# A change to a kernel

A Trainium2 kernel in Tile. Each change is traced through the code before it is run; then its result is given, and at the end why.

## The inputs

From the reference program:

~~~python
D_MODEL = 1024
BATCH = 1
SEQ = 256
DEPTH = 2
HEAD_DIM = 64
N_HEADS_TOTAL = D_MODEL // HEAD_DIM
N_HEADS_FOX = N_HEADS_TOTAL // 2
N_HEADS_SB = N_HEADS_TOTAL - N_HEADS_FOX
N_HEADS_SWA = N_HEADS_TOTAL
N_KV_SWA = max(1, N_HEADS_SWA // 8)
WINDOW = 128
Q_BLOCK = 128
ROPE_THETA = 500000.0
ROPE_DIM = HEAD_DIM // 4
D_FF = ((8 * D_MODEL // 3 + 127) // 128) * 128
N_EXPERTS = 8
TOP_K = 2
D_FF_EXPERT = 7 * D_MODEL // 2
D_PLE = 256
LN_EPS = 1e-5
N_EVEN = (DEPTH + 1) // 2
N_ODD = DEPTH // 2
DEEPNORM_ALPHA = (2.0 * DEPTH) ** 0.25
DEEPNORM_BETA = (8.0 * DEPTH) ** -0.25
FOX_W = N_HEADS_FOX * HEAD_DIM
SB_W = N_HEADS_SB * HEAD_DIM
AB_IN = 3 * FOX_W + N_HEADS_FOX + 3 * SB_W
AB_SPLITS = [FOX_W, 2 * FOX_W, 3 * FOX_W, 3 * FOX_W + N_HEADS_FOX,
             3 * FOX_W + N_HEADS_FOX + SB_W, 3 * FOX_W + N_HEADS_FOX + 2 * SB_W]
SWA_IN = (N_HEADS_SWA + 2 * N_KV_SWA) * HEAD_DIM
kernel_name = 'fox_stickbreak_swa_sink_moe_deepnorm_ple'
def setup_inputs(seed: int = 0) -> dict:
    key = jax.random.key(seed)
    ks = jax.random.split(key, 20)
    nrm = lambda k, shape, s: jax.random.normal(k, shape, F32) * s
    return {
        'x': nrm(ks[0], (BATCH, SEQ, D_MODEL), 1.0),
        'p': nrm(ks[1], (DEPTH, BATCH, SEQ, D_PLE), 1.0),
        'ln_mix_g': 1.0 + nrm(ks[2], (DEPTH, D_MODEL), 0.02),
        'ln_mix_b': nrm(ks[3], (DEPTH, D_MODEL), 0.02),
        'ln_ffn_g': 1.0 + nrm(ks[4], (DEPTH, D_MODEL), 0.02),
        'ln_ffn_b': nrm(ks[5], (DEPTH, D_MODEL), 0.02),
        'ab_w_in': nrm(ks[6], (N_EVEN, D_MODEL, AB_IN), D_MODEL ** -0.5),
        'ab_b_f': jax.random.uniform(ks[7], (N_EVEN, N_HEADS_FOX), F32, 1.0, 5.0),
        'ab_w_out': nrm(ks[8], (N_EVEN, FOX_W + SB_W, D_MODEL), (FOX_W + SB_W) ** -0.5 * DEEPNORM_BETA),
        'c_w_qkv': nrm(ks[9], (N_ODD, D_MODEL, SWA_IN), D_MODEL ** -0.5),
        'c_sinks': nrm(ks[10], (N_ODD, N_HEADS_SWA), 1.0),
        'c_w_out': nrm(ks[11], (N_ODD, N_HEADS_SWA * HEAD_DIM, D_MODEL), (N_HEADS_SWA * HEAD_DIM) ** -0.5 * DEEPNORM_BETA),
        'ffn_w_gate_up': nrm(ks[12], (N_EVEN, D_MODEL, 2 * D_FF), D_MODEL ** -0.5),
        'ffn_w_down': nrm(ks[13], (N_EVEN, D_FF, D_MODEL), D_FF ** -0.5 * DEEPNORM_BETA),
        'router_w': nrm(ks[14], (N_ODD, D_MODEL, N_EXPERTS), D_MODEL ** -0.5),
        'router_b': nrm(ks[15], (N_ODD, N_EXPERTS), 0.01),
        'moe_w_gate_up': nrm(ks[16], (N_ODD, N_EXPERTS, D_MODEL, 2 * D_FF_EXPERT), D_MODEL ** -0.5),
        'moe_w_down': nrm(ks[17], (N_ODD, N_EXPERTS, D_FF_EXPERT, D_MODEL), D_FF_EXPERT ** -0.5 * DEEPNORM_BETA),
        'ple_w_gate': nrm(ks[18], (DEPTH, D_MODEL, D_MODEL), D_MODEL ** -0.5),
        'ple_w_proj': nrm(ks[19], (DEPTH, D_PLE, D_MODEL), D_PLE ** -0.5 * 0.5),
    }
def setup_inputs(seed=0):
    import zlib
    import numpy as np
    out = dict(_drawn_inputs(seed))
    spreads = {}
    factors = {'c_sinks': 6.513, 'router_b': 7.297}
    for name, (base, spread) in spreads.items():
        noise = np.random.default_rng([zlib.crc32(name.encode()), seed]).standard_normal(out[name].shape)
        drawn = base * np.exp(spread * noise) if base else spread * noise
        out[name] = __import__('jax').numpy.asarray(drawn.astype(out[name].dtype))
    for name, factor in factors.items():
        out[name] = (out[name] * factor).astype(out[name].dtype)
    return out
~~~

## The kernel

This version passes the check below. Parts that the changes do not touch are left out, as marked.

~~~python
# ... lines 1 to 3 stand in the diff
import concourse.tile as tile
from concourse import mybir
from concourse._compat import with_exitstack
F32 = mybir.dt.float32
F32R = mybir.dt.float32r
BF16 = mybir.dt.bfloat16
I32 = mybir.dt.int32
AF = mybir.ActivationFunctionType
ALU = mybir.AluOpType
AX = mybir.AxisListType
P = 128
S = 256
D = 1024
NB = S // P
DFF = 2816
NE = 8
# ... lines 20 to 23 left out
EPS = 1e-5
# ... lines 25 to 28 left out
def shape_constants():
# ... lines 30 to 43 left out
    for b in range(NB):
        ang = ((b * P + i).astype(np.float32)[:, None] * inv[None, :]).astype(np.float32)
        co, si = np.cos(ang), np.sin(ang)
        c[:, C_ROPE + 32 * b:C_ROPE + 32 * (b + 1)] = np.concatenate([co, co, -si, si], axis=1)
    c[:, C_E8:C_E8 + 8] = (i % 32)[:, None] == np.arange(8)[None, :]
    e = np.arange(NE)
    c[0:8, C_RC:C_RC + 8] = np.eye(8)
    c[:, C_LT:C_LT + 64] = (e[None, :] < e[:, None]).reshape(-1)
    return c
@with_exitstack
def trunk(ctx: ExitStack, tc: tile.TileContext, cst, x, p, ln_mix_g, ln_mix_b, ln_ffn_g, ln_ffn_b, ab_w_in,
# ... lines 55 to 61 stand in the diff
    big = ctx.enter_context(pool("big"))
    rawp = ctx.enter_context(pool("rawp", reuse_waits="tile"))
    psA = ctx.enter_context(pool("psA", 4, space=bass.MemoryType.PSUM))
    psM = ctx.enter_context(pool("psM", 4, space=bass.MemoryType.PSUM))
    sm = ctx.enter_context(pool("sm"))
    HLW = 1024
    TMB = 1
    RB = 8
    TURNS = "2p3p4p5p6ppp107"
    LOOK, LOOKD = 2, 1
    KT = 3
# ... lines 73 to 81 stand in the diff
    def mis():
        return psM.tile([P, 512], F32, tag="mis", name="mis")
    def small(cols, name, bufs=2, dt=F32):
        return sm.tile([P, cols], dt, tag=name, name=name, bufs=bufs)
    def xtile():
        return big.tile([P, D], F32, tag="x", name="x", bufs=2)
    A.preload_act_table_set("natural_log_exp_and_others")
    c = cp.tile([P, C_ATT], F32, name="c")
    A.dma_start(c[:, :P], cst[:, :P])
    xs = [xtile() for _ in range(NB)]
    def load_x(b):
        for n in range(2):
            nc.sync.dma_start(xs[b][:, 512 * n:512 * (n + 1)], x[0, b * P:(b + 1) * P, 512 * n:512 * (n + 1)])
    w_first = [rawp.tile([P, 2048], F32, tag="raw", name="raw", bufs=7) for _ in range(2)]
# ... lines 96 to 99 left out
    load_first(0)
    nc.sync.dma_start(xs[0][:, 512:], x[0, 0:P, 512:])
    for k in range(1, 4):
        load_first(k)
    load_first(4, 4)
    ident = c[:, C_ID:C_ID + P]
    rw = cp.tile([P, 8, NE], F32, name="rw")
    identR = cp.tile([P, P], F32R, name="identR")
    triB = cp.tile([P, P], BF16, name="triB")
    onesB = cp.tile([P, P], BF16, name="onesB")
    V.memset(onesB, 1.0)
# ... lines 111 to 118 stand in the diff
        with after(afterL):
            return h, (eng or V).tensor_tensor(dstL, src, dstH, op=ALU.subtract)
    def rawtile(dt=F32):
        return rawp.tile([P, 2048], dt, tag="raw", name="raw", bufs=7)
    def gemm(hl, lhs, nk, w, col0, width, accs, seg=4, kh=2, korder=None, loaded=None, raws=None):
        segs = []
        k0 = 0
        while k0 < nk:
            n = min(4, nk - k0) if nk - k0 > seg else nk - k0
            segs.append((k0, n))
            k0 += n
        for k0, kn in segs:
            parts = {}
            for r0 in range(k0, k0 + kn, 4):
                rn = min(4, k0 + kn - r0)
                if raws:
                    raw = raws[r0 // 4]
                else:
                    raw = rawtile()
                    d0 = korder[r0] if korder else r0
                    nc.sync.dma_start(
                        raw[:, :rn * width].rearrange("p (k n) -> p k n", n=width),
                        w[d0 * P:(d0 + rn) * P, col0:col0 + width].rearrange("(k p) n -> p k n", p=P))
                step = 1 if raws and r0 == 0 else kh
                for s in range(0, rn, step):
                    m = min(step, rn - s)
                    H = hl.tile([P, HLW], F32R, tag="H", name="H")
                    L = hl.tile([P, HLW], F32R, tag="L", name="L")
                    split(H[:, :m * width], L[:, :m * width], raw[:, s * width:(s + m) * width])
                    for i in range(m):
                        parts[r0 + s + i] = (H[:, i * width:(i + 1) * width], L[:, i * width:(i + 1) * width])
            for b in range(NB):
# ... lines 151 to 153 left out
                for k in range(k0, k0 + kn):
                    H, L = parts[k]
                    for j, (a, W) in enumerate(((0, H), (0, L), (1, H))):
                        T.matmul(accs[b][:, :width], lhs(b, a, k), W,
                                 start=(k == 0 and j == 0), stop=(k == nk - 1 and j == 2))
    def gemm_full(hl, lhs, nk, w, seg=8, kh=2, korder=None):
        accs = [[None, None] for _ in range(NB)]
        for n in range(2):
            ac = [acc() for _ in range(NB)]
            gemm(hl, lhs, nk, w, 512 * n, 512, ac, seg, kh, korder)
            for b in range(NB):
                accs[b][n] = ac[b]
        return accs
    turned = [None]
    def tr4(src, n=4):
        ps = mis()
        for i in range(n):
            turned[0] = T.transpose(ps[:, i * P:(i + 1) * P], src[:, i * P:(i + 1) * P], ident)
        return ps
    def xTtile():
        return big.tile([P, 2, 8, P], F32R, tag="xT", name="xT", bufs=2)
    def tsplit(src, dst, n=8):
        for c0 in range(0, n, 4):
            m = min(4, n - c0)
            ps = tr4(src[:, c0 * P:(c0 + m) * P], m)
            pv = ps[:, :m * P].rearrange("p (k t) -> p k t", t=P)
            last = split(dst[:, 0, c0:c0 + m, :], dst[:, 1, c0:c0 + m, :], pv)
        return last
    def lhs_tok(tiles):
        return lambda b, a, k: tiles[b][:, a, k, :]
    def lnp(g_ap, b_ap):
        g = big.tile([P, D], F32, tag="lng", name="lng", bufs=1)
        bt = big.tile([P, D], F32, tag="lnb", name="lnb", bufs=1)
        nc.sync.dma_start(g, g_ap.broadcast_to([P, D]))
        nc.sync.dma_start(bt, b_ap.broadcast_to([P, D]))
        return g, bt
    def ln(z, o, g, bt, st=None):
        if st is None:
            st = small(12, "st")
            for n in range(2):
                V.bn_stats(st[:, 6 * n:6 * (n + 1)], z[:, 512 * n:512 * (n + 1)])
        mv = small(2, "mv")
        V.bn_aggr(mv, st)
        ve = small(1, "ve")
        V.tensor_scalar(ve, mv[:, 1:2], EPS, None, op0=ALU.add)
        rs = small(1, "rs")
        G.tensor_tensor(rs, ve, mhalf, op=ALU.pow)
        for n in range(2):
            sl = slice(512 * n, 512 * (n + 1))
            V.scalar_tensor_tensor(o[:, sl], z[:, sl], mv[:, 0:1], g[:, sl], op0=ALU.subtract, op1=ALU.mult)
            last = V.scalar_tensor_tensor(o[:, sl], o[:, sl], rs, bt[:, sl], op0=ALU.mult, op1=ALU.add)
        return last
    def resid_ln(b, xo, accs, g, bt):
        st = small(12, "st")
        for n in range(2):
            z = xo[:, 512 * n:512 * (n + 1)]
            V.scalar_tensor_tensor(z, z, ALPHA, accs[n], op0=ALU.mult, op1=ALU.add)
            V.bn_stats(st[:, 6 * n:6 * (n + 1)], z)
        ln(xo, xo, g, bt, st)
        return xo
    mhalf = cp.tile([P, 1], F32, name="mhalf")
    V.memset(mhalf, -0.5)
    def to_xT(tiles):
        r = []
        for b in range(NB):
            t = xTtile()
            tsplit(tiles[b], t)
            r.append(t)
        return r
    def p_prep(layer, hl, pt, pT, HL=None):
        for b in range(NB):
            nc.sync.dma_start(pt[b], p[layer, 0, b * P:(b + 1) * P, :])
            tsplit(pt[b], pT[b], 2)
        w = ple_w_proj[layer].rearrange("(k p) n -> p k n", p=P)
        raw = rawtile()
        nc.sync.dma_start(raw.rearrange("p (k n) -> p k n", n=D), w)
        if HL is None:
            HL = [[hl.tile([P, HLW], F32R, tag=tag, name=tag) for tag in "HL"] for k in range(2)]
        for k in range(2):
            split(*HL[k], raw[:, D * k:D * (k + 1)])
        return pT, HL
    def p_part(prep, b, n, ac):
        pT, HL = prep
        for k in range(2):
            for j, (a, w) in enumerate(((0, 0), (0, 1), (1, 0))):
                T.matmul(ac, pT[b][:, a, k, :], HL[k][w][:, 512 * n:512 * (n + 1)],
                         start=(k == 0 and j == 0), stop=(k == 1 and j == 2))
        return ac
    def p_proj(layer, hl, pt, pT):
        prep = p_prep(layer, hl, pt, pT)
        accs = [[None, None] for _ in range(NB)]
        for n in range(2):
            for b in range(NB):
                accs[b][n] = p_part(prep, b, n, acc())
# ... lines 248 to 252 left out
    def ple_out(b, xt, accs, pp, wp, dst, tag="sg"):
        for n in range(2):
            sl = slice(512 * n, 512 * (n + 1))
            sg = wp.tile([P, 512], F32, tag=tag, name="sg", bufs=2)
# ... lines 257 to 297 left out
    xT = [xTtile()]
# ... lines 299 to 311 left out
    with pool("hl0", 5, side="right") as hl, ExitStack() as es0:
# ... lines 313 to 364 left out
        def sb_b(t, r2):
            ws = []
            for ps, sp in r2:
                kw = dict(start=False, stop=True, skip_group_check=True)
# ... lines 369 to 376 left out
            po = r2[0][0]
# ... lines 378 to 395 left out
        def fox_b(t, r2):
            ws = [soft_b(ps, e, at) for ps, e in r2]
            po = r2[0][0]
# ... lines 399 to 424 left out
        A.activation(t1, t1, AF.Exp, scale=-1.0)
        A.activation(t1, t1, AF.Ln, bias=1.0)
        lf = at.tile([P, NB, 8], F32, name="lf")
        V.scalar_tensor_tensor(lf, fa, 0.0, t1, op0=ALU.min, op1=ALU.subtract)
        lfr = at.tile([P, NB, P], F32, tag="rh", name="lfr", bufs=2)
        G.memset(lfr, 0.0)
        for i, sg in enumerate((-1.0, -1.0, 1.0, 1.0)):
# ... lines 432 to 457 left out
        g, bt = lnp(ln_mix_g[0:1, :], ln_mix_b[0:1, :])
# ... lines 459 to 462 left out
        with pool("ff", 1, reuse_waits="tile") as ff:
            xT = to_xT(xs)
# ... lines 465 to 467 left out
            for f0 in range(0, DFF, 512):
# ... lines 469 to 473 left out
                hT = ff.tile([P, 2, 4, S], F32R, tag="hT", name="hT", bufs=6)
# ... lines 475 to 480 left out
            g, bt = lnp(ln_ffn_g[0:1, :], ln_ffn_b[0:1, :])
            accs = gemm_full(hl, lambda b, a, k: hTs[k // 4][:, a, k % 4, b * P:(b + 1) * P], DFF // P,
                             ffn_w_down[0])
            pt = ff.tile([P, NB, 256], F32, tag="hT", name="pt", bufs=6)
            pT = ff.tile([P, NB, 2, 2, P], F32R, tag="hT", name="pT", bufs=6)
            pacc = p_proj(0, hl, [pt[:, b] for b in range(NB)], [pT[:, b] for b in range(NB)])
            xs = [resid_ln(b, xs[b], accs[b], g, bt) for b in range(NB)]
        with pool("pl", 1, reuse_waits="tile") as pl:
            xT = to_xT(xs)
            pp = pl.tile([P, NB, D], F32, name="pp")
# ... lines 491 to 494 left out
        with pool("at1", 1, reuse_waits="tile") as at:
            xT = to_xT(xs)
# ... lines 497 to 542 left out
            def swa_b(t, r2):
                ws = [soft_b(ps, e, at) for ps, e in r2]
                po = r2[0][0]
# ... lines 546 to 562 left out
            g, bt = lnp(ln_mix_g[1:2, :], ln_mix_b[1:2, :])
# ... lines 564 to 566 left out
        moe = ctx.enter_context(pool("moe", 1, reuse_waits="tile"))
        pm_first = [moe.tile([P, 2, P], F32, tag="pm%d" % b, name="pm", bufs=2) for b in range(NB)]
    hl = ctx.enter_context(pool("hl1", HLB, side="right", reuse_waits="tile"))
    ring = ctx.enter_context(pool("ring", 1, side="right", reuse_waits="tile")) if RB else None
    turn = [0]
    def ringtile(dt=F32):
        i = TURNS[turn[0] % len(TURNS)]
        turn[0] += 1
        if i != "p":
            return ring.tile([P, 2048], dt, tag="raw" + i, name="raw", bufs=1)
        return rawtile(dt)
    [ring.tile([P, 2048], F32, tag="raw%d" % i, name="raw", bufs=1) for i in range(RB)]
    iota = c[:, C_IOTA:C_IOTA + P]
    lt = c[:, C_LT:C_LT + 64].rearrange("p (j i) -> p j i", i=NE)
    mask = cp.tile([P, NB, NE], F32, name="mask")
    maskB = cp.tile([P, NB, NE], BF16, name="maskB")
    order = cp.tile([P, NB, NE], F32, name="order")
    gate = cp.tile([P, NB, NE], F32, name="gate")
    rank = cp.tile([P, NB, NE], F32, name="rank")
# ... lines 586 to 588 left out
    first = [acc() for _ in range(2)]
    def place_first(b):
        return V.tensor_scalar(pm_first[b][:, 0, :], iota, rank[:, b, 0:1], mask[:, b, 0:1], op0=ALU.is_equal, op1=ALU.mult)
    def gather_first(b):
        for k in range(8):
            T.matmul(first[k // 4][:, (k % 4) * P:(k % 4 + 1) * P], xs[b][:, k * P:(k + 1) * P], pm_first[b][:, 0, :],
                     start=(b == 0 and k % 4 == 0), stop=(b == NB - 1), skip_group_check=True)
    made = [None]
    def wsplit(src, n, *after, eng=None):
        H = hl.tile([P, HLW], F32R, tag="H", name="H")[:, :n]
        L = hl.tile([P, HLW], F32R, tag="L", name="L")[:, :n]
        made[0] = split(H, L, src, *after, eng=eng)
        return H, L
    cols = [slice(FQ * q, min(FQ * (q + 1), FE)) for q in range(4)]
    chunks = [(c_.stop - c_.start) // P for c_ in cols]
    def fetch_(dst, src):
        with after(queued[0]):
            queued[0] = nc.sync.dma_start(dst, src)
    queued = [None]
    def load_gu(dst, e, q, k, s=slice(0, 2)):
# ... lines 609 to 611 left out
    for i, tag in AHEAD:
        if tag == "raw":
            t = ringtile()
        elif tag == "HL":
            t = [hl.tile([P, HLW], F32, tag=g, name="raw0") for g in "HL"]
        elif tag == "lng":
            t = [big.tile([P, D], F32, tag=g, name="raw0", bufs=1) for g in ("lng", "lnb")]
        elif tag == "xlo":
            t = [moe.tile([P, D], F32, tag="xlo", name="raw0", bufs=2) for g in range(2)]
        elif tag == "h":
            t = [moe.tile([P, FQ], F32, tag=g, name="raw0", bufs=1) for g in ("h", "ys")]
        else:
            t = moe.tile([P, 2048], F32, tag="hT", name="raw0", bufs=1)
# ... lines 625 to 631 left out
    def early(i, afterH, afterL):
        prepared[0, 0, i // 2, i % 2] = wsplit(ahead[0, i // 2][i % 2], FQ, afterH, afterL)
        return made[0]
    prepared = {}
    for b in range(NB):
        t = big.tile([P, 2, 8, P], F32, tag="xT", name="xTf", bufs=2)
        for k0 in range(0, 8, 4):
            ps = tr4(xs[b][:, k0 * P:(k0 + 4) * P])
            with after(h0 if b else None):
                A.copy(t[:, 0, k0:k0 + 4, :], ps.rearrange("p (k t) -> p k t", t=P))
        ps = mis()
        for k in range(8):
            q = T.matmul(ps[0:NE, 0:P], rw[:, k, :], t[:, 0, k, :], start=(k == 0), stop=(k == 7))
        turned_in.append(A.copy(lgT[0:NE, :], ps[0:NE, 0:P]))
        T.matmul(ps[:, P:P + NE], lgT, c[0:64, C_RC:C_RC + NE], start=True, stop=True)
        lps.append(ps)
        if b == 0:
            h0 = early(0, turned_in[0], None)[0]
    for b in range(NB):
        ps = lps[b]
        lg = small(NE, "lg")
        V.tensor_copy(lg, ps[:, P:P + NE])
        lgs.append(lg)
        li = lg[:, None, :].to_broadcast([P, NE, NE])
        lj = lg[:, :, None].to_broadcast([P, NE, NE])
        gt = small(128, "gt", 1).rearrange("p (j s i) -> p j s i", s=2, i=NE)
        V.tensor_tensor(gt[:, :, 1, :], li, lj, op=ALU.is_equal)
        V.tensor_tensor(gt[:, :, 0, :], li, lj, op=ALU.is_gt)
        V.tensor_tensor(gt[:, :, 1, :], gt[:, :, 1, :], lt, op=ALU.mult)
        V.tensor_reduce(order[:, b, :], gt.rearrange("p j s i -> p j (s i)"), axis=AX.X, op=ALU.add)
        V.tensor_scalar(maskB[:, b, :], order[:, b, :], 2.0, None, op0=ALU.is_lt)
        V.tensor_scalar(mask[:, b, :], order[:, b, :], 2.0, None, op0=ALU.is_lt)
        ps = mis()
        for a in range(b + 1):
            T.matmul(ps[:, 0:NE], triB if a == b else onesB, maskB[:, a, :], start=(a == 0), stop=(a == b))
        ranked = V.tensor_copy(rank[:, b, :], ps[:, 0:NE])
        placed.append(place_first(b))
        gather_first(b)
        if b:
            for i in range(1, EARLY):
                ready = early(i, turned_in[1], placed[1])
                if i < EARLYL:
                    readyL = ready[1]
    accx = xs
    @contextmanager
    def after_gather():
        with tc.issue_after(moved[0].ins), tc.issue_after(moved[1].ins):
            yield
    def keep_x():
        with after_gather():
            for b in range(NB):
                xHL.append((big.tile([P, D], F32R, tag="lng" if b == 0 else "lnb", name="xhi", bufs=1),
                            moe.tile([P, D], F32R, tag="xlo", name="xlo", bufs=2)))
                split(*xHL[b], xs[b])
                A.mul(xs[b], xs[b], ALPHA)
    def gates():
        with after_gather():
            ps = mis()
            for b in range(NB):
                T.matmul(ps[:, 0:NE], onesB, maskB[:, b, :], start=(b == 0), stop=(b == NB - 1))
            V.tensor_reduce(cnt, ps[:, 0:NE], axis=AX.X, op=ALU.max)
            V.tensor_copy(cnti, cnt)
            for b in range(NB):
                oh = small(2 * NE, "oh")
                for r in range(2):
                    V.tensor_scalar(oh[:, NE * r:NE * (r + 1)], order[:, b, :], float(r), None, op0=ALU.is_equal)
                pr = small(2 * NE, "pr")
                for r in range(2):
                    V.tensor_tensor(pr[:, NE * r:NE * (r + 1)], oh[:, NE * r:NE * (r + 1)], lgs[b], op=ALU.mult)
                m = small(2, "m")
                V.tensor_reduce(m, pr.rearrange("p (r e) -> p r e", e=NE), axis=AX.X, op=ALU.add)
                gg = small(2, "gg")
                V.tensor_tensor(gg[:, 0:1], m[:, 1:2], m[:, 0:1], op=ALU.subtract)
                A.activation(gg[:, 0:1], gg[:, 0:1], AF.Exp)
                V.tensor_scalar(gg[:, 1:2], gg[:, 0:1], 1.0, None, op0=ALU.add)
                V.reciprocal(gg[:, 1:2], gg[:, 1:2])
                V.tensor_tensor(gg[:, 0:1], gg[:, 0:1], gg[:, 1:2], op=ALU.mult)
# ... lines 709 to 715 stand in the diff
            for q in range(4):
                items += [(e, q, k, s) for k in range(8) for s in range(2 if q < 3 else 1)]
                if e or q:
                    items += [(e - (q == 0), (q - 1) % 4, k) for k in range(chunks[q - 1])]
        items += [(NE - 1, 3, k) for k in range(chunks[3])]
        used, passed = [0], [None]
# ... lines 722 to 729 stand in the diff
                    for i in range(0, 2, step):
                        fetch_(raw[:, D * i:D * (i + step)].rearrange("p (k n) -> p k n", n=D),
                               wd[:, 8 * q + k + i:8 * q + k + i + step, :])
                return wsplit(raws[0][:, D * (k % 2):D * (k % 2 + 1)], D)
            if q == 3:
                if k % 2 == 0:
                    raws[2] = t = ringtile()
                    for i in range(2):
                        load_gu(t[:, D * i:D * (i + 1)].rearrange("p (s n) -> p s n", s=2), e, q, k + i)
                return wsplit(raws[2][:, D * (k % 2):D * (k % 2 + 1)], D)
            if s == 0:
                raws[2] = ahead.pop((q, k), None) if slot0 == 0 and e == 0 else None
                if raws[2] is None:
                    t = ringtile()
                    load_gu(t.rearrange("p (s n) -> p s n", s=2), e, q, k)
                    raws[2] = [t[:, FQ * s:FQ * (s + 1)] for s in range(2)]
            hold = slot0 == 0 and e == 0 and q == 0 and k < 6
            with after_gather() if hold else nullcontext():
                return wsplit(raws[2][s], FQ)
        def emit(n):
            for it in items[used[0]:used[0] + n]:
                if it not in split_:
                    split_[it] = prepared.pop(it, None) or fetch(*it)
        def weights(*it):
# ... lines 754 to 756 left out
            return split_.pop(it)
        def places(e0, n, dt):
            pm = []
            for b in range(NB):
                t = moe.tile([P, 2, P], dt, tag="pm%d" % b, name="pm", bufs=2)[:, :n, :]
                for i in range(n):
                    rk = rank[:, b, e0 + i:e0 + i + 1]
                    if slot0:
                        rs = small(1, "rk")
                        V.tensor_scalar(rs, rk, -float(slot0), None, op0=ALU.add)
                        rk = rs
                    V.tensor_scalar(t[:, i, :], iota, rk, mask[:, b, e0 + i:e0 + i + 1], op0=ALU.is_equal, op1=ALU.mult)
                pm.append(t)
            return pm
        def gather1(e):
            pm = places(e, 1, F32) if e else pm_first
            xg = xTtile()
            for k0 in range(0, 8, 4):
                ps = mis() if e else first[k0 // 4]
                for k in range(4 if e else 0):
                    for b in range(NB):
                        T.matmul(ps[:, k * P:(k + 1) * P], xs[b][:, (k0 + k) * P:(k0 + k + 1) * P], pm[b][:, 0, :],
                                 start=(b == 0), stop=(b == NB - 1))
                moved = split(xg[:, 0, k0:k0 + 4, :], xg[:, 1, k0:k0 + 4, :], ps.rearrange("p (k t) -> p k t", t=P),
                              None if e else ready[0], None if e else readyL)
            st[e] = dict(xg=xg, pm=[t[:, 0, :] for t in pm])
            return moved
        def gather(e0):
            pm = places(e0, 2, F32R)
            xg = [xTtile(), xTtile()]
            for k in range(8):
                ps = mis()
                for a in range(2):
                    for b in range(NB):
                        T.matmul(ps[:, S * a:S * (a + 1)], xHL[b][a][:, k * P:(k + 1) * P],
                                 pm[b].rearrange("p e t -> p (e t)"), start=(b == 0), stop=(b == NB - 1))
                pv_ = ps.rearrange("p (a e t) -> p a e t", a=2, e=2)
                for i in range(2):
                    A.copy(xg[i][:, :, k, :], pv_[:, :, i, :])
            for i in range(2):
                st[e0 + i] = dict(xg=xg[i], pm=[t[:, i, :] for t in pm])
        def gate_up(e, q, hooks={}):
            xg = st[e]["xg"]
            nn = chunks[q] // 4
            ac = [acc() for _ in range(2 * nn)]
            for k in range(8):
                for s in range(nn):
                    H, L = weights(e, q, k, s)
                    for n in range(2):
                        sl = slice(512 * n, 512 * (n + 1))
                        for j, (a, W) in enumerate(((0, H), (0, L), (1, H))):
                            mm = T.matmul(ac[2 * s + n], xg[:, a, k, :], W[:, sl],
                                          start=(k == 0 and j == 0), stop=(k == 7 and j == 2))
                if k in hooks:
                    hooks[k](mm)
            emit(LOOK)
            h = moe.tile([P, FQ], F32, tag="h", name="h", bufs=1)
            with tc.issue_after(made[0][0].ins) if LOOK else nullcontext():
                for n in range(nn):
                    sl = slice(512 * n, 512 * (n + 1))
                    A.activation(h[:, sl], ac[n], AF.Silu)
                    V.tensor_tensor(h[:, sl], h[:, sl], ac[nn + n], op=ALU.mult)
            st[e]["h%d" % q] = h
        def trans(e, q):
            if e == NE - 1 and q == 3:
                hT = ringtile(F32R).rearrange("p (a k t) -> p a k t", a=2, k=8)
            else:
                hT = moe.tile([P, 2, 8, P], F32R, tag="hT", name="hT", bufs=1)
# ... lines 825 to 831 stand in the diff
            hT = st[e]["hT%d" % q]
            held = 2 if e == NE - 1 and q == 3 else 1
            for k0 in range(0, chunks[q], held):
                W_ = [weights(e, q, k) for k in range(k0, k0 + held)]
                for n in range(2):
                    sl = slice(512 * n, 512 * (n + 1))
                    for k in range(k0, k0 + held):
                        H, L = W_[k - k0]
# ... lines 840 to 847 stand in the diff
        def scatter(e):
            def turn_back(after, dt=F32R):
                pT = st[e]["pT"] = moe.tile([P, NB, P], dt, tag="pTe", name="pTe", bufs=1)
                ps = mis()
                with tc.issue_after(after.ins) if after else nullcontext():
                    for b in range(NB):
                        T.matmul(ps[:, b * P:(b + 1) * P], st[e]["pm"][b],
                                 ident if st[e]["pm"][b].dtype == F32 else identR, start=True, stop=True)
                A.copy(pT, ps[:, :S].rearrange("p (b t) -> p b t", b=NB))
            def half(n):
                def go(after):
                    ys = moe.tile([P, 2, 512], F32R, tag="ys", name="ys", bufs=1)
                    split(ys[:, 0], ys[:, 1], st[e]["y"][n])
                    for b in range(NB):
                        po = mis()
                        with tc.issue_after(after.ins):
                            for a in range(2):
                                T.matmul(po, st[e]["pT"][:, b, :], ys[:, a], start=(a == 0), stop=(a == 1))
# ... lines 866 to 888 stand in the diff
            gather(0)
        else:
            moved.extend(gather1(0))
        for e in range(NE):
            for q in range(4):
                gate_up(e, q, dict(zip(SC, scatter(e - 1))) if q == 1 and e else {})
                if slot0 == 0 and e == 0 and q == 0:
                    gates()
# ... lines 897 to 902 stand in the diff
                    down(e - 1, 3)
                if q == 3 and e % 2 and e + 1 < NE:
                    gather(e + 1)
# ... lines 906 to 1000 stand in the diff
        tail(P)
_INS = ['x', 'p', 'ln_mix_g', 'ln_mix_b', 'ln_ffn_g', 'ln_ffn_b', 'ab_w_in', 'ab_b_f', 'ab_w_out', 'c_w_qkv',
        'c_sinks', 'c_w_out', 'ffn_w_gate_up', 'ffn_w_down', 'router_w', 'router_b', 'moe_w_gate_up',
        'moe_w_down', 'ple_w_gate', 'ple_w_proj']
def kernel(**inputs):
    import concourse.bacc as bacc
    from concourse.bass_utils import run_bass_kernel_spmd
    nc = bacc.Bacc("TRN2", target_bir_lowering=False, num_devices=1, dynamic_dma_scratch_size=SCRATCH)
    arrays = {"in_cst": shape_constants()}
    for n in _INS:
        arrays["in_" + n] = np.ascontiguousarray(inputs[n])
    args = {n[3:]: nc.dram_tensor(n, a.shape, mybir.dt.from_np(a.dtype), kind="ExternalInput").ap()
            for n, a in arrays.items()}
    args["out"] = nc.dram_tensor("out", (1, S, D), F32, kind="ExternalOutput").ap()
    with tile.TileContext(nc) as tc:
        trunk(tc, **args)
    r = run_bass_kernel_spmd(nc, [arrays], core_ids=[0])
    return r.results[0]["out"]
~~~

## The check

Each version is built for the chip and then run in the instruction-level simulator with its race detector on. The run must end, and the outputs must be finite and agree with the reference within bounds. A version can fail by a data race, a semaphore race, a deadlock, NaN or inf, wrong values, a read of memory that it has not written, or a refusal by the build. The simulator fills memory that was never written with NaN and refuses most reads of bytes that still belong to an earlier tile. Tile gives a tile its slot at its first write; tiles of one tag take their slots in the order in which the code first writes them, while other ready work may be reordered; a deadlock over slots is found when the kernel is built.

## Change 1, to the kernel above

~~~diff
--- before.py
+++ after.py
@@ -1,3 +1,4 @@
+import functools
 import numpy as np
 from contextlib import ExitStack, contextmanager, nullcontext
 import concourse.bass as bass
@@ -55,7 +56,26 @@
           ab_b_f, ab_w_out, c_w_qkv, c_sinks, c_w_out, ffn_w_gate_up, ffn_w_down, router_w, router_b,
           moe_w_gate_up, moe_w_down, ple_w_gate, ple_w_proj, out):
     nc = tc.nc
-    V, A, T, G = nc.vector, nc.scalar, nc.tensor, nc.gpsimd
+    class Engine:
+        kept = False
+        def __init__(self, eng):
+            self.eng, self.last = eng, None
+        def __getattr__(self, name):
+            def issue(*args, **kw):
+                with after(self.last if Engine.kept else None):
+                    self.last = getattr(self.eng, name)(*args, **kw)
+                return self.last
+            return issue
+    @contextmanager
+    def in_order():
+        for eng in (V, A, T, G):
+            eng.last = None
+        Engine.kept = True
+        yield
+        Engine.kept = False
+    def after(ins):
+        return tc.issue_after(ins.ins) if ins else nullcontext()
+    V, A, T, G = (Engine(eng) for eng in (nc.vector, nc.scalar, nc.tensor, nc.gpsimd))
     def pool(name, bufs=1, **kw):
         return tc.tile_pool(name=name, bufs=bufs, **kw)
     cp = ctx.enter_context(pool("cp"))
@@ -73,9 +93,7 @@
     SC = (0, 2, 5)
     HLB = 4
     EARLY, EARLYL = 2, 2
-    TBP, TB0, TB1, TB2 = (8,), (8,), (8,), (8,)
-    NLAST = 2
-    POOLW = {(0, 0, 0): (1, 0), (0, 0, 2): (1, 0), (0, 4, 0): (0, 0), (0, 4, 2): (0, 0), (1, 0, 0): (1, 0), (1, 0, 2): (1, 0), (1, 4, 0): (1, 0), (1, 4, 2): (0, 0)}
+    NLAST = (256, 256)
     AHEAD = ((0, "raw"), (1, "raw"), (2, "raw"), (3, "raw"), (4, "raw"), (5, "raw"), (6, "raw"), (9, "raw"), (10, "raw"), (11, "raw"), (12, "raw"), (13, "raw"), (7, "hT"), (8, "h"), (14, "lng"), (15, "xlo"))
     def acc():
         return psA.tile([P, 512], F32, tag="acc", name="acc")
@@ -111,8 +129,6 @@
     lgT = cp.tile([64, P], F32, name="lgT")
     V.memset(lgT, 0.0)
     V.memset(lgT[32:33, :], 1.0)
-    def after(ins):
-        return tc.issue_after(ins.ins) if ins else nullcontext()
     def split(dstH, dstL, src, afterH=None, afterL=None, eng=None):
         with after(afterH):
             h = A.copy(dstH, src)
@@ -709,7 +725,7 @@
                 V.tensor_scalar(gate[:, b, :], oh[:, 0:NE], gg[:, 1:2], None, op0=ALU.mult)
                 V.scalar_tensor_tensor(gate[:, b, :], oh[:, NE:2 * NE], gg[:, 0:1], gate[:, b, :],
                                        op0=ALU.mult, op1=ALU.add)
-    def experts(slot0, begin, finish):
+    def experts(slot0, finish):
         st = {}
         items, raws, split_ = [], {}, {}
         for e in range(NE):
@@ -722,8 +738,6 @@
         def fetch(e, q, k, s=None):
             if s is None:
                 if k % 2 == 0:
-                    if e == NE - 1 and q == 3:
-                        begin(k)
                     raws[0] = raw = ringtile()
                     wd = moe_w_down[0, e].rearrange("(k p) n -> p k n", p=P)
                     step = 1 if e == NE - 1 and q == 3 and k == 2 else 2
@@ -825,7 +839,7 @@
             with tc.issue_after(passed[0].ins) if passed[0] else nullcontext():
                 tsplit(st[e]["h%d" % q], hT, chunks[q])
             st[e]["hT%d" % q] = hT
-        def down(e, q, lastmm=None):
+        def down(e, q):
             if q == 0:
                 st[e]["y"] = [mis(), mis()]
             y = st[e]["y"]
@@ -840,8 +854,6 @@
                         for j, (a, W) in enumerate(((0, H), (0, L), (1, H))):
                             mm = T.matmul(y[n], hT[:, a, k, :], W[:, sl], start=(q == 0 and k == 0 and j == 0),
                                           stop=(q == 3 and k == chunks[3] - 1 and j == 2))
-                            if lastmm is not None:
-                                lastmm.append(mm)
                 if k == min(KT, chunks[q] - 1):
                     passed[0] = mm
             emit(LOOKD)
@@ -866,23 +878,9 @@
                         add(e, b, n, po)
                 return go
             return turn_back, half(0), half(1)
-        def scatter_end(e):
-            ys = moe.tile([P, 2, 512], F32, tag="ys", name="ys", bufs=1)
-            stats = [small(12, "st") for b in range(NB)]
-            done = None
-            for n in range(2):
-                (A.copy if n == 0 else V.tensor_copy)(ys[:, n], st[e]["y"][n])
-                for b in range(NB):
-                    po = acc()
-                    T.matmul(po, st[e]["pT"][:, b, :], ys[:, n], start=True, stop=True)
-                    with after(done if n and b else None):
-                        add(e, b, n, po)
-                        V.bn_stats(stats[b][:, 6 * n:6 * (n + 1)], accx[b][:, 512 * n:512 * (n + 1)])
-                    if n:
-                        done = finish(b, stats[b], done)
         def add(e, b, n, po):
             sl = slice(512 * n, 512 * (n + 1))
-            V.scalar_tensor_tensor(accx[b][:, sl], po, gate[:, b, e:e + 1], accx[b][:, sl],
+            return V.scalar_tensor_tensor(accx[b][:, sl], po, gate[:, b, e:e + 1], accx[b][:, sl],
                                    op0=ALU.mult, op1=ALU.add)
         if slot0:
             queued[0] = None
@@ -897,6 +895,8 @@
                 if slot0 == 0 and e == 0 and q == 1:
                     gather1(1)
                     keep_x()
+                if slot0 == 0 and e == 1 and q == 0:
+                    turn_p()
                 if q:
                     down(e, q - 1)
                 elif e:
@@ -906,95 +906,166 @@
                 trans(e, q)
         scatter(NE - 1)[0](None, F32)
         down(NE - 1, 3)
-        begin(8)
-        scatter_end(NE - 1)
+        finish(st[NE - 1]["y"], st[NE - 1]["pT"], functools.partial(add, NE - 1))
+    pT1 = moe.tile([P, NB, 2, 2, P], F32R, name="pT1")
+    def turn_p():
+        pt = moe.tile([P, NB, 256], F32, tag="ys", name="pt", bufs=1)
+        nc.sync.dma_start(pt, p[1, 0].rearrange("(b p) n -> p b n", p=P))
+        for b in range(NB):
+            tsplit(pt[:, b], pT1[:, b], 2)
     def tail(slot0):
-        x2, xT, gb, wraw, sgs, prep, pp = [], [], [], [], [], [], []
-        w = ple_w_gate[1].rearrange("(k p) n -> p k n", p=P)
-        def load_w(n, k0):
-            raw = ringtile()
-            nc.sync.dma_start(raw.rearrange("p (k n) -> p k n", n=512), w[:, k0:k0 + 4, 512 * n:512 * (n + 1)])
-            wraw.append(raw)
-        def begin(i):
-            if i in TBP:
-                pt = ringtile()
-                prep.append(pt[:, :512].rearrange("p (b n) -> p b n", b=NB))
-                nc.sync.dma_start(prep[0], p[1, 0].rearrange("(b p) n -> p b n", p=P))
-                pw = ringtile()
-                nc.sync.dma_start(pw.rearrange("p (k n) -> p k n", n=D), ple_w_proj[1].rearrange("(k p) n -> p k n", p=P))
-                pT = moe.tile([P, NB, 2, 2, P], F32R, tag="h", name="pT", bufs=1)
+        HL, sgs = [[], []], []
+        def finish(y, pT, add):
+            pw, gb = ringtile(), ringtile()
+            nc.sync.dma_start(pw.rearrange("p (k n) -> p k n", n=D), ple_w_proj[1].rearrange("(k p) n -> p k n", p=P))
+            nc.sync.dma_start(gb[:, :D], ln_ffn_g[1:2, :].broadcast_to([P, D]))
+            nc.sync.dma_start(gb[:, D:], ln_ffn_b[1:2, :].broadcast_to([P, D]))
+            g, bt = gb[:, :D], gb[:, D:]
+            w = ple_w_gate[1].rearrange("(k p) n -> p k n", p=P)
+            raws = []
+            for n in range(2):
+                for k0 in (0, 4):
+                    raws.append(ringtile())
+                    nc.sync.dma_start(raws[-1].rearrange("p (k n) -> p k n", n=512),
+                                      w[:, k0:k0 + 4, 512 * n:512 * (n + 1)])
+            pp = ringtile().rearrange("p (b n) -> p b n", b=NB)
+            x2t = moe.tile([P, NB, D], F32, tag="hT", name="x2", bufs=1)
+            x2 = [x2t[:, b, :] for b in range(NB)]
+            xT = [xTtile() for b in range(NB)]
+            ys = moe.tile([P, 2, 512], F32, tag="ys", name="ys", bufs=1)
+            stats, mv, ve, rs = ([small(m, name) for b in range(NB)] for m, name in ((12, "st"), (2, "mv"), (1, "ve"), (1, "rs")))
+            pHL = [[hl.tile([P, HLW], F32R, tag=tag, name=tag) for tag in "HL"] for k in range(2)]
+            half = [slice(0, 512), slice(512, D)]
+            pos, pps, tps = {}, {}, {}
+            def place(b, n):
+                pos[b, n] = acc()
+                T.matmul(pos[b, n], pT[:, b, :], ys[:, n], start=True, stop=True)
+            def take(b, n):
+                add(b, n, pos[b, n])
+                V.bn_stats(stats[b][:, 6 * n:6 * (n + 1)], accx[b][:, half[n]])
+            def spread(b):
+                V.bn_aggr(mv[b], stats[b])
+                V.tensor_scalar(ve[b], mv[b][:, 1:2], EPS, None, op0=ALU.add)
+                G.tensor_tensor(rs[b], ve[b], mhalf, op=ALU.pow)
+            def norm1(b, n):
+                V.scalar_tensor_tensor(x2[b][:, half[n]], accx[b][:, half[n]], mv[b][:, 0:1], g[:, half[n]],
+                                       op0=ALU.subtract, op1=ALU.mult)
+            def norm2(b, n):
+                V.scalar_tensor_tensor(x2[b][:, half[n]], x2[b][:, half[n]], rs[b], bt[:, half[n]],
+                                       op0=ALU.mult, op1=ALU.add)
+            def project(b, n):
+                pps[b, n] = p_part(([pT1[:, i] for i in range(NB)], pHL), b, n, mis())
+            def keep_p(b, n):
+                A.copy(pp[:, b, half[n]], pps[b, n])
+            def turn(b, n):
+                tps[b, n] = tr4(x2[b][:, half[n]]).rearrange("p (k t) -> p k t", t=P)
+            def x_high(b, n):
+                A.copy(xT[b][:, 0, 4 * n:4 * n + 4, :], tps[b, n])
+            def x_low(b, n):
+                V.tensor_tensor(xT[b][:, 1, 4 * n:4 * n + 4, :], tps[b, n], xT[b][:, 0, 4 * n:4 * n + 4, :],
+                                op=ALU.subtract)
+            def pw_low(k, n):
+                G.tensor_tensor(pHL[k][1][:, half[n]], pw[:, D * k:D * (k + 1)][:, half[n]], pHL[k][0][:, half[n]],
+                                op=ALU.subtract)
+            def w_src(i):
+                return raws[i // 2][:, D * (i % 2):D * (i % 2 + 1)]
+            def w_high(i):
+                if i < 2:
+                    H, L = (hl.tile([P, HLW], F32R, tag=tag, name=tag) for tag in "HL")
+                else:
+                    t = ringtile(F32R)
+                    H, L = t[:, :D], t[:, D:]
+                w_hl.append((H, L))
+                HL[i // 4].extend((H[:, half[j]], L[:, half[j]]) for j in range(2))
+                A.copy(H, w_src(i))
+            def w_low(i, eng):
+                eng.tensor_tensor(w_hl[i][1], w_src(i), w_hl[i][0], op=ALU.subtract)
+            w_hl = []
+            def gate(b, n, c0, m, by):
+                sl = slice(c0, c0 + m)
+                ac = acc()
+                runs = ((0, 0), (1, 0), (0, 1))
+                order_ = [(k, r) for h in range(0, 8, by) for r in runs for k in range(h, h + by)]
+                for i, (k, (a, v)) in enumerate(order_):
+                    T.matmul(ac[:, sl], xT[b][:, a, k, :], HL[n][k][v][:, sl], start=(i == 0), stop=(i == 23))
+                o = slice(512 * n + sl.start, 512 * n + sl.stop)
+                sg = moe.tile([P, 512], F32, tag=("h", "ys")[len(sgs) % 2], name="sg", bufs=1)[:, sl]
+                sgs.append(sg)
+                return sg, ac[:, sl], b, o
+            def ple(sg, ac, b, o):
+                A.activation(sg, ac, AF.Sigmoid)
+                V.tensor_tensor(sg, sg, pp[:, b, o], op=ALU.mult)
+                V.tensor_tensor(x2[b][:, o], x2[b][:, o], sg, op=ALU.add)
+                nc.sync.dma_start(out[0, b * P:(b + 1) * P, o], x2[b][:, o])
+            with in_order():
+                A.copy(ys[:, 0], y[0])
+                A.copy(pHL[0][0], pw[:, :D])
+                G.tensor_copy(pHL[1][0], pw[:, D:])
+                A.copy(ys[:, 1], y[1])
+                pw_low(0, 0)
+                pw_low(1, 0)
                 for b in range(NB):
-                    tsplit(prep[0][:, b], pT[:, b], 2)
-                prep[:] = [[pT[:, b] for b in range(NB)],
-                           [wsplit(pw[:, D * k:D * (k + 1)], D, eng=G) for k in range(2)]]
-            if i in TB0:
-                gb.append(ringtile())
-                nc.sync.dma_start(gb[0][:, :D], ln_ffn_g[1:2, :].broadcast_to([P, D]))
-                nc.sync.dma_start(gb[0][:, D:], ln_ffn_b[1:2, :].broadcast_to([P, D]))
-            if i in TB1:
-                load_w(0, 0)
-            if i in TB2:
-                load_w(0, 4)
-        def project(b):
-            if not pp:
-                pp.append(ringtile().rearrange("p (b n) -> p b n", b=NB))
-            for n in range(2):
-                A.copy(pp[0][:, b, 512 * n:512 * (n + 1)], p_part(prep, b, n, mis()))
-        def finish(b, stats, before):
-            if b == 0:
-                x2t = moe.tile([P, NB, D], F32, tag="hT", name="x2", bufs=1)
-                x2.extend([x2t[:, 0, :], x2t[:, 1, :]])
-            g, bt = gb[0].rearrange("p (k n) -> p k n", k=2)[:, 0, :], gb[0][:, D:]
-            with after(before):
-                normed = ln(accx[b], x2[b], g, bt, stats)
-            if b == 0:
-                project(0)
-            xT.append(xTtile())
-            h, l = tsplit(x2[b], xT[b])
-            if b == 0:
-                project(1)
-                split_x.append((h, l))
-            return normed
-        split_x = []
-        experts(slot0, begin, finish)
-        HL = []
-        for n in range(2):
-            HL.append([])
-            for k0 in range(0, 8, 4):
-                if n:
-                    load_w(n, k0)
-                raw = wraw.pop(0)
-                for k in range(0, 4, 2):
-                    eng, a = POOLW[n, k0, k]
-                    if n:
-                        t = ringtile(F32R)
-                        H, L = t[:, :D], t[:, D:]
-                        with after(split_x[0][0]):
-                            h = A.copy(H, raw[:, 512 * k:512 * (k + 2)])
-                        l = (G if eng else V).tensor_tensor(L, raw[:, 512 * k:512 * (k + 2)], H, op=ALU.subtract)
-                    else:
-                        H, L = wsplit(raw[:, 512 * k:512 * (k + 2)], D, None if eng else split_x[0][0],
-                                      None if eng else split_x[0][1], eng=G if eng else None)
-                    HL[n] += [(H[:, 512 * i:512 * (i + 1)], L[:, 512 * i:512 * (i + 1)]) for i in range(2)]
-        for b in range(NB):
-            for n in range(2):
-                m = NLAST if n and b else 1
-                for c0 in range(m):
-                    sl = slice(512 // m * c0, 512 // m * (c0 + 1))
-                    ac = acc()
-                    runs = ((0, 0), (0, 1), (1, 0))
-                    order_ = [(k, r) for k in range(8) for r in runs]
-                    if b == 0:
-                        order_ = [(k, r) for h in range(0, 8, 4) for r in (runs[0], runs[2], runs[1]) for k in range(h, h + 4)]
-                    for i, (k, (a, v)) in enumerate(order_):
-                        T.matmul(ac[:, sl], xT[b][:, a, k, :], HL[n][k][v][:, sl], start=(i == 0), stop=(i == 23))
-                    o = slice(512 * n + sl.start, 512 * n + sl.stop)
-                    sg = moe.tile([P, 512], F32, tag=("h", "ys")[len(sgs) % 2], name="sg", bufs=1)[:, sl]
-                    sgs.append(sg)
-                    A.activation(sg, ac[:, sl], AF.Sigmoid)
-                    V.tensor_tensor(sg, sg, pp[0][:, b, o], op=ALU.mult)
-                    V.tensor_tensor(x2[b][:, o], x2[b][:, o], sg, op=ALU.add)
-                    nc.sync.dma_start(out[0, b * P:(b + 1) * P, o], x2[b][:, o])
+                    for n in range(2):
+                        place(b, n)
+                pw_low(0, 1)
+                for n in range(2):
+                    take(0, n)
+                spread(0)
+                pw_low(1, 1)
+                for b in range(NB):
+                    project(b, 0)
+                    keep_p(b, 0)
+                for n in range(2):
+                    norm1(0, n)
+                for n in range(2):
+                    norm2(0, n)
+                w_high(0)
+                w_high(1)
+                w_low(0, G)
+                w_low(1, G)
+                project(0, 1)
+                for n in range(2):
+                    turn(0, n)
+                    x_high(0, n)
+                keep_p(0, 1)
+                project(1, 1)
+                take(1, 0)
+                for n in range(2):
+                    x_low(0, n)
+                w_high(2)
+                w_high(3)
+                keep_p(1, 1)
+                w_low(2, V)
+                w_low(3, V)
+                late = [gate(0, 0, 0, 512, 4)]
+                take(1, 1)
+                spread(1)
+                w_high(4)
+                w_high(5)
+                w_low(4, G)
+                for n in range(2):
+                    norm1(1, n)
+                for n in range(2):
+                    norm2(1, n)
+                w_low(5, G)
+                w_high(6)
+                w_high(7)
+                late.append(gate(0, 1, 0, 512, 4))
+                for n in range(2):
+                    turn(1, n)
+                    x_high(1, n)
+                for n in range(2):
+                    x_low(1, n)
+                w_low(6, G)
+                w_low(7, V)
+                for t in late:
+                    ple(*t)
+                ple(*gate(1, 0, 0, 512, 8))
+                c0 = 0
+                for m in NLAST:
+                    ple(*gate(1, 1, c0, m, 8))
+                    c0 += m
+        experts(slot0, finish)
     tail(0)
     top = nc.values_load(cnti[0:1, 0:1], min_val=0, max_val=S)
     with tc.If(top > P):
~~~

### Trace

1. Hunks, in order.
- Import: adds `functools`.
- Engines: `V, A, T, G` become `Engine` wrappers. Inside `in_order()` each call is issued after that engine's previous call. `after` moves up.
- Constants: `TBP..TB2` and `POOLW` go; `NLAST` becomes `(256, 256)`.
- `experts(slot0, finish)`: `begin` goes, also from `fetch`; `down` loses `lastmm`; `scatter_end` goes; `add` returns its instruction.
- Loop: `turn_p()` runs at e=1, q=0 of the first pass. The end calls `finish(y, pT, partial(add, 7))`.
- `pT1`: a new `moe` tile [P, 2, 2, 2, 128] F32R, 4096 bytes per partition. `turn_p` uses tag `ys` for `pt` and two `mis` banks.
- `tail`: rewritten with an explicit order. It touches ring tiles, tags `hT`, `ys`, `h`, `xT`, `H`, `L`, and PSUM tags `acc` and `mis`.

2. Wrapper. `__getattr__` runs only for names not found, so `eng`, `last` and `kept` resolve normally. `after` is a closure name, defined before the first engine call. Outside `in_order` it receives None and gives `nullcontext()`. `in_order` clears all four `last` values, so no edge crosses from older work. Closed by `eng.last = None`.

3. `turn_p`. Does `pt` take slot `ys` while something holds it? Earlier users are the AHEAD `("h", "ys")` weights of expert 0, marked (8, "h"), and the next is `half(0)` of `scatter(0)`, whose hooks run in `gate_up(1, 1)`. `turn_p` follows `gate_up(1, 0)`, so first writes go raw0, pt, ys. `pt` is 2048 bytes in a 4096-byte slot. `tsplit(pt[:, b], pT1[:, b], 2)` has m=2, and `dst[:, 0, 0:2, :]` fits [P, 2, 2, 128]. PSUM is read by A and V only, never by G. In the `slot0=P` pass `pT1` is only read and keeps its data. The step closes.

4. Space grows by the 4096 bytes of `pT1`, while the old `pT` shared tag `h`. Pool sizes depend on lines left out, so no total can be formed; this stays a small risk.

5. Ring slots. `TURNS` has 15 characters: seven "p" and eight numbered, 15 distinct slots. Calls near the end: `down(7, 2)` emits item (7,3,0), one tile; `trans(7, 3)` takes one for hT; the fetch at k=2 takes one. `finish` takes pw, gb, four raws and pp, then six tiles in `w_high(2..7)`. That is 3+13=16. Only the sixteenth, `w_high(7)`, repeats a slot, that of the first down weights, whose splits are finished by `down(7, 3)`. pp is first written by `keep_p(0, 0)`, before `w_high(2)` writes its tile. No cycle.

6. PSUM `acc`, four slots. `place` takes four (pos00, pos01, pos10, pos11) on TensorE. `gate(0,0)` needs pos00 back, read by `take(0, 0)` far earlier on V. `gate(0,1)` needs pos01, `gate(1,0)` needs pos10 (`take(1, 0)`), the first 256-column gate needs pos11 (`take(1, 1)`), and the last needs the bank of `late[0]`, freed by its Sigmoid. Each release precedes its claimant without passing through it.

7. PSUM `mis`, four slots, two being y until the `ys` copies. Order: P00, P10, P01, T00, T01, P11, T10, T11. T01 needs P00 back (`keep_p(0, 0)`, issued on A before `x_high(0, 0)`). P11 needs P10 back (`keep_p(1, 0)`). T10 needs P01 back (`keep_p(0, 1)`). T11 needs T00 back (`x_high(0,0)`, `x_low(0,0)`). All are placed earlier in their engine's order, so there is no deadlock.

8. SBUF tags. `H` and `L` have four slots each: pHL takes two and `w_high(0)`, `w_high(1)` take two, after the down weights retire. First writes of `L` go `pw_low(0,0)`, `pw_low(1,0)`, `w_low(0)`, `w_low(1)`, all on G in that order. `xT` takes both slots, whose xg tiles ended with `gate_up(7, 3)`. `x2` takes `hT`, last read by `down(7, 2)`; it has 2048 floats, the same size. `sg` goes h, ys, h, ys, h with each predecessor finished by its `ple`.

9. Operand legality. The G instructions read `pw`, `pHL`, `raws`, the `H` tiles of `w_high(0)` and `w_high(1)` and ring tiles, all SBUF, plus `ve` and `mhalf`. The Trainium skill's PSUM page bars GpSimd from PSUM, and none touches it. `pw_low(0, 0)` reads `pHL[0][0]`, written by the A copy above it; `pw_low(1, 0)` reads the G copy. `project(b, 0)` reads L's first half, `pw_low(k, 0)`; `project(0, 1)` reads the second, `pw_low(k, 1)`, already issued. These close.

10. Who writes each half of `HL` before `gate` reads it? `w_high(i)` extends `HL[i // 4]` by two entries, so `HL[0]` holds i=0..3 as k=0..7, and `HL[1]` holds i=4 (k 0,1), i=5 (k 2,3), i=6 (k 4,5), i=7 (k 6,7). The H half is written by `A.copy(H, w_src(i))` in the same call. The L half is written only by `w_low(i, ...)`.
- `gate(0, 0, 0, 512, 4)`: before it stand `w_low(0, G)`, `w_low(1, G)`, `w_low(2, V)`, `w_low(3, V)`. All eight L pieces exist.
- `gate(0, 1, 0, 512, 4)`: before it stand `w_low(4, G)`, `w_low(5, G)`, `w_high(6)`, `w_high(7)`. The calls `w_low(6, G)` and `w_low(7, V)` stand after it, behind `turn(1, n)` and `x_low(1, n)`.

11. Does that gate really read the L halves of i=6 and 7? With by=4, `order_` is h=0: (0,0), (1,0), (0,1) for k 0..3, then h=4 the same for k 4..7. Entries 0 to 7 and 12 to 19 read H. Entries 8 to 11 read L of k 0..3, written by `w_low(4)` and `w_low(5)`. Entries 20 to 23 have (a, v) = (0, 1) and k=4..7, so they read `HL[1][4..7][1]`, that is `t[:, D:]` of the tiles made by `w_high(6)` and `w_high(7)`.

12. Could the deferral in `late` save it? `late` holds only the arguments of `ple`. The `T.matmul` loop stands in `gate` and is traced at the call. Tile's dependencies come from access history in code order, so the later `w_low(6)` is a write after a read and waits for the matmul; nothing makes the matmul wait for `w_low`. Within the tile, `A.copy` into `t[:, :D]` gives it its slot, but `t[:, D:]` has no write of this tile yet.

13. What do those bytes hold? They are the upper 4096 bytes per partition of ring slots used earlier by other tiles, such as expert weights. So they still belong to an earlier tile, a read the simulator refuses. No engine order or reordering can turn this around, since the dependency runs the wrong way.

14. After that, `gate(1, 0)` and `gate(1, 1)` follow all eight `w_low` calls and are in order; x_low of b=1 precedes them. The output DMA follows the add into `x2`.

15. Weighing. The slot orders, PSUM turns and pT1 all close; space is an unlikely remainder. The certain fault is entries 20 to 23 of `gate(0, 1, 0, 512, 4)` reading the L halves of i=6 and 7 before `w_low(6, G)` and `w_low(7, V)` write them. It is met on every schedule in the first `tail(0)`. Forecast: a refused read of bytes that this tile never wrote and that still hold another tile's data. Wrong values would be the outcome only if such a read went unchecked.

Verdict before the run: it reads memory that it has not written, or goes out of bounds (chance of passing: 4 in 100).

### Result

The version read memory that it had not written, or went out of bounds.

~~~text
RuntimeError: Attempt to read data for sbuf tensor raw_12760 (id: 2490) accessed memory that's potentially conflicting with
  - raw_12520 (line 592, id: 2441)
~~~

## Trying a fix

Steps 10 to 13 found this. raw_12760 is a ring tile made by `w_high(6)` or `w_high(7)`, likely the first, whose low half is read first. Its bytes still belong to raw_12520, since `w_low(6, G)` and `w_low(7, V)` follow `gate(0, 1, 0, 512, 4)`.

~~~diff
--- before.py
+++ after.py
@@ -1051,4 +1051,6 @@
                 w_high(6)
                 w_high(7)
+                w_low(6, G)
+                w_low(7, V)
                 late.append(gate(0, 1, 0, 512, 4))
                 for n in range(2):
@@ -1057,6 +1059,4 @@
                 for n in range(2):
                     x_low(1, n)
-                w_low(6, G)
-                w_low(7, V)
                 for t in late:
                     ple(*t)
~~~

All eight low pieces of `HL[1]` are now written before the gate that reads them. The moved calls wait only for `w_high(6)`, `w_high(7)` and earlier work on G and V, none of which needs `gate(0, 1)` or `turn(1, n)`, so no cycle arises over the fixed engine orders. No tile or byte is added. The remaining risk is a second fault in the rewritten tail that the refused read hid; the other reads recount cleanly, so passing is likely. Chance of passing: 88 in 100.

The patched version passed the check.

The run confirms that `gate(0, 1, 0, 512, 4)` lacked only the writes by `w_low(6, G)` and `w_low(7, V)`, and that nothing behind the refused read fails the check; the patched version was not run on a chip. The patch cures the fault and keeps the rest of the change. It gives up a placement: on V, `x_low(1, n)` now stands behind `w_low(7, V)`.

## Why change 1 failed

The rule comes from the check's description: the simulator refuses most reads of bytes that still belong to an earlier tile. Dependencies follow code order, so a later `w_low` waits for the matmul and never the reverse.

Before the change, the loop that fills `HL` wrote every high and low half ahead of the matmul loop.

On a chip the four matmuls would add products with stale bytes into the sum (not run). That follows from the code, so the fault is real there too.

The trace in hindsight. Steps 10 to 13 decided it: the map from i to k, the contents of entries 20 to 23, and the direction of the dependency. These steps hold.

The first result settles step 4's open doubt about space: the build was accepted and the run reached the read. Step 4 rested on left-out pool sizes. Step 15 named no second fault, and the patched version's pass shows none that the check can find.

To carry over. When the parts of an operand, such as its high and low halves, have separate writers, expand each matmul group's entry list and check that every part it reads is written earlier in code order. Deferring only the group's epilogue, as `late` does, does not defer its reads.
